# A change to a kernel

A Trainium2 kernel in raw Bass. Each change is traced through the code before it is run; then its result is given, and at the end why.

## The inputs

From the reference program:

~~~python
D_MODEL = 1024
BATCH = 1
SEQ = 256
DEPTH = 2
CTX_LEN = 256
GRID_W = 64
N_MIXERS = 2
N_HEADS = 8
HEAD_DIM = 64
V_DIM = 2 * HEAD_DIM
QK_WIDTH = N_HEADS * 2 * HEAD_DIM
V_WIDTH = N_HEADS * V_DIM
ROPE_THETA = 10000.0
ROPE_PAIRS = HEAD_DIM // 4
N_FOURIER_GROUPS = 4
FOURIER_GROUP = D_MODEL // N_FOURIER_GROUPS
D_FF = 2816
N_MOD = 9
Q_BLOCK = 128
EPS = 1e-6
N_ATTN_LAYERS = (DEPTH + N_MIXERS - 1) // N_MIXERS
N_FOURIER_LAYERS = DEPTH // N_MIXERS
DEPTH_2 = 1
CHUNK = 64
SB_BLOCK = 128
SB_HEADS = 8
SB_HEAD_DIM = 64
SB_WIDTH = SB_HEADS * SB_HEAD_DIM
RET_HEADS = 8
RET_QK_DIM = 64
RET_V_DIM = 128
RET_QK_WIDTH = RET_HEADS * RET_QK_DIM
RET_V_WIDTH = RET_HEADS * RET_V_DIM
IN_COLS = 3 * SB_WIDTH + 2 * RET_QK_WIDTH + 2 * RET_V_WIDTH
N_BRANCHES = 2
ROPE_BASE = 10000.0
N_GROUPS = 4
EXPERTS_PER_GROUP = 4
N_EXPERTS = N_GROUPS * EXPERTS_PER_GROUP
TOP_K_IN_GROUP = 2
D_FF_EXPERT = 512
_drawn_inputs = setup_inputs
def setup_inputs(seed=0):
    out = dict(first_inputs(seed))
    for name, value in second_inputs(seed + 1).items():
        if name != "x":
            out[name + "_2"] = value
    return out
def setup_inputs(seed=0):
    import zlib
    import numpy as np
    out = dict(_drawn_inputs(seed))
    spreads = {}
    factors = {'attn_q_g': 3.68,
     'attn_k_g': 4.026,
     'attn_lam_q1': 3.816,
     'attn_lam_k1': 5.071,
     'attn_lam_q2': 3.929,
     'attn_lam_k2': 8.0,
     'norm_mix_g_2': 2.679,
     'b_gate_2': 6.304,
     'ret_norm_g_2': 5.062,
     'norm_ffn_g_2': 3.184,
     'b_group_router_2': 4.149,
     'b_expert_router_2': 4.061,
     'norm_final_g_2': 2.841}
    for name, (base, spread) in spreads.items():
        noise = np.random.default_rng([zlib.crc32(name.encode()), seed]).standard_normal(out[name].shape)
        drawn = base * np.exp(spread * noise) if base else spread * noise
        out[name] = __import__('jax').numpy.asarray(drawn.astype(out[name].dtype))
    for name, factor in factors.items():
        out[name] = (out[name] * factor).astype(out[name].dtype)
    return out
~~~

## The kernel

This version passes the check below. Parts that the changes do not touch are left out, as marked.

~~~python
from contextlib import ExitStack
import numpy as np
import concourse.bass as bass
from concourse import mybir
F32 = mybir.dt.float32
F32R = mybir.dt.float32r
ALU = mybir.AluOpType
ACT = mybir.ActivationFunctionType
AX_X = mybir.AxisListType.X
P = 128
D = 1024
KD = D // P
SEQ = 256
CTX = 256
BOTH = SEQ + CTX
X_COLS = slice(CTX, BOTH)
# ... lines 17 to 22 left out
THIRDS = (8, 8, 6)
# ... lines 24 to 66 left out
XG_SLOTS = 4 * P
# ... lines 68 to 101 left out
SKEW = TURN - LINE
NORM_W = BOTH + TURN // 4
H_COLS = slice(CTX - LINE // 4, BOTH - LINE // 4)
SHIFT_COLS = 2
X_SHIFT = slice(CTX, BOTH + SHIFT_COLS)
N_COLS_LATE = SEQ + SHIFT_COLS
# ... lines 108 to 145 left out
    before = (i[:, None] < i[None, :]).astype(np.float32)
    put("keep", np.concatenate([before, np.ones((P, P)), before], 1))
    put("first", np.tile(np.array([4.0, 3.0, 2.0, 1.0]), (P, 1)))
# ... lines 149 to 197 left out
def phases():
    table, r = {}, 0
    for name, rounds, nk in stream():
        table[name] = (r, rounds, nk)
        r += rounds
    return table
def stream():
    def ffn(name):
        for t, size in enumerate(THIRDS):
# ... lines 207 to 217 left out
    yield "sbq", 1, KD
    yield "sbk", 1, KD
    yield "rq", 1, KD
    yield "sbv", 1, KD
    yield "rk", 1, KD
    yield "rv", 2, KD
    yield "gates", 4, KD
    yield "sbout", 2, 4
    yield "rg", 2, KD
    yield "retout", 2, KD
    yield "wout", 2, KD
def build(nc, t, out):
# ... lines 230 to 234 left out
    with ExitStack() as ctx:
# ... lines 236 to 256 left out
        nhi = sb("nhi", KD * NORM_W, F32R, at=nhi_at + SKEW)
        nlo = sb("nlo", KD * BOTH, F32R, at=nlo_at + SKEW)
        ring_lo = sb("ring_lo", KD * BOTH, F32R, at=nlo_at)
        assert nhi_at % TURN == nlo_at % TURN == PHASE
        assert SKEW + 4 * (CTX + SEQ + SHIFT_COLS) <= 4 * NORM_W and SKEW <= TURN
# ... lines 262 to 306 left out
        x_rstd = [sb(f"x_rstd{i}", 4 * BOTH, at=at) for i, at in enumerate((region, region + 4 * KD * BOTH))]
# ... lines 308 to 315 left out
        A = At(region)
# ... lines 317 to 339 left out
        A = At(region)
# ... lines 341 to 347 left out
        A = At(region)
        sbq = A("sbq", 4 * SEQ)
        sbk = A("sbk", 4 * SEQ)
        sbv = A("sbv", 2 * 512)
        rq = A("rq", 4 * SEQ)
        rk = A("rk", 4 * SEQ)
        rvt = A("rvt", 2 * D)
        rg = A("rg", KD * SEQ)
        gates = A("gates", 16 * SEQ)
# ... lines 357 to 364 left out
        A = At(region)
# ... lines 366 to 376 left out
        order = A("order", 4, mybir.dt.int32)
# ... lines 378 to 389 left out
        def bank(b, n=512, first=0, parts=slice(0, P)):
            return ps[parts, 512 * b + first:512 * b + first + n]
# ... lines 392 to 436 left out
        def x_half(x):
            return x[:, :].rearrange("p (k n) -> p k n", k=KD)[:, :, X_COLS]
# ... lines 439 to 487 left out
        split_no = {i: q for q, i in enumerate(SPLIT)}
# ... lines 489 to 537 left out
        def chunk(x, c, width=None, part=slice(0, BOTH)):
            width = width or (NORM_W if x is nhi else BOTH)
            w = (part.stop if part.stop is not None else width) - (part.start or 0)
            return x[:, bass.ds(c * width + (part.start or 0), w)]
# ... lines 542 to 567 left out
        def tok(T):
            return slice(BOTH - T, BOTH)
# ... lines 570 to 602 left out
        def shift_column(rest):
            return nhi[:, :].rearrange("p (k n) -> p k n", k=KD)[:, :, BOTH + rest:BOTH + rest + 1]
# ... lines 605 to 607 left out
        S = {}
# ... lines 609 to 612 left out
        for name in ("in_lam", "v_done", "qk_summed", "in_dft", "in_dec0", "in_dec1", "ro_scaled", "in_router", "router_scaled",
# ... lines 614 to 619 left out
                     "rs_done", "rw_done", "ro_done", "ro_spread", "ro_sq", "ro_ss", "ro_var", "ro_rstd", "ro_full", "ro_hi", "ro_lo",
# ... lines 621 to 641 left out
        beside0 = ph["rq"][0]
# ... lines 643 to 646 left out
        def _(sp):
            def mod_unit(l, m, dst, landed_):
                sp.dma_start(dst.rearrange("p (k n) -> p k n", k=KD), k128(t["w_mod"][l])[:, :, bass.ds(m * MOD_W, MOD_W)]).then_inc(landed_, 16)
            def slab(r, u, nk, src, first=False):
                if not first:
                    sp.wait_ge(lo_ready, U * (r - 1) + u + 1)
                sp.dma_start(raw[:, u * SLOT:u * SLOT + nk * P].rearrange("p (k n) -> p k n", k=nk), src).then_inc(landed[u], 16)
            def cols_of(w, c):
                return k128(w)[:, :, bass.ds(c * P, P)]
            def first_slab(u):
                slab(0, u, KD, cols_of(t["ffn1_w_gu"][0], u // 2 + (D_FF // P if u % 2 else 0)), first=True)
            def first_unit(m):
                mod_unit(0, UNIT_ORDER[m], mod_early[m][:, :], slot_landed[m])
            for i, src in enumerate((t["ctx"], t["x"])):
# ... lines 661 to 719 left out
            def ffn(name, w_gu, w_d, mods=False, ahead=None):
                at = 0
                for th, size in enumerate(THIRDS):
# ... lines 723 to 726 left out
                    for i0, i1 in zip(cuts, cuts[1:]):
                        if r0 + i0 == 0:
                            continue
                        def up(i):
                            for u in range(U):
                                slab(i + r0, u, KD, cols_of(w_gu, 2 * i + (at + u // 2 + (D_FF // P if u % 2 else 0))))
# ... lines 733 to 742 left out
                    for i in range(rounds):
                        for u in range(U):
# ... lines 745 to 747 left out
                            slab(r0 + i, u, size, k128(w_d[at * P:(at + size) * P, :])[:, :, c * P:(c + 1) * P])
# ... lines 749 to 752 left out
            def plain(name, w, c0, nk=KD, after=None):
                r0, rounds, _ = ph[name]
                for i in range(rounds):
                    for u in range(U):
                        c = c0 + U * i + u
                        slab(r0 + i, u, nk, k128(w)[:, :, c * P:(c + 1) * P])
                        if after:
                            after(U * i + u)
# ... lines 761 to 771 left out
            for i, name in enumerate(("attn_lam_q1", "attn_lam_k1", "attn_lam_q2", "attn_lam_k2")):
# ... lines 773 to 788 left out
            for name, c0 in (("sbq", 0), ("sbk", 4), ("rq", 12), ("sbv", 8), ("rk", 16), ("rv", 20)):
# ... lines 790 to 800 left out
            sp.wait_ge(evacuated, 4 * ph["sbq"][0])
# ... lines 802 to 807 left out
            plain("gates", t["w_gate_2"][0], 0, after=decays("gates"))
            plain("sbout", t["w_sb_out_2"][0], 0, 4, after=decays("sbout"))
            plain("rg", w, 28, after=decays("rg"))
            plain("retout", t["w_ret_out_2"][0], 0)
# ... lines 812 to 817 left out
            def group_at(p, ready):
                sp.wait_ge(S["rt_order"], ready)
                groups[p] = sp.value_load(order[0:1, p:p + 1], min_val=0, max_val=N_GROUPS - 1)
# ... lines 821 to 856 left out
        def _(act):
# ... lines 858 to 862 left out
            def split_hi(r, u, nk, wait_done=True):
# ... lines 864 to 866 left out
                nc.scalar.activation(hi[:, u * SLOT:u * SLOT + nk * P], raw[:, u * SLOT:u * SLOT + nk * P], ACT.Copy).then_inc(hi_ready, 1)
            def plain(name, side=None, squares=None, mods=None, late=None):
                r0, rounds, nk = ph[name]
                def body(i, last):
                    for u in range(U):
                        if mods is not None:
                            if i == u == 0:
                                mod_scale(r0 - mods, 0, r0 - mods)
                            if U * i + u + 1 < U * rounds:
                                mod_scale(r0 - mods + i + (u + 1) // U, (u + 1) % U, r0 - mods + i)
                        if squares and i == 0 and u == 0:
                            nc.scalar.activation(rootc[:, :], epsc[:, :], ACT.Sqrt)
                        n_k = next_nk(name) if last else nk
                        final = squares and last and u == U - 1
                        if n_k and not final:
                            split_hi(i + (r0 + 1), u, n_k)
                        if squares:
                            square(squares[0], squares[1], U * i + u, U * (r0 + i) + u + 1)
                        if late:
                            late_hi(late, U * i + u)
                        if n_k and final:
                            split_hi(i + (r0 + 1), u, n_k)
                        if side:
                            side(U * i + u)
                if side or squares or mods is not None:
                    for i in range(rounds):
                        body(i, i == rounds - 1)
                else:
                    run(act, rounds, body)
# ... lines 896 to 911 left out
            def hidden_pair(r, p, T, j, split0, split1):
# ... lines 913 to 916 left out
                nc.scalar.activation(chunk(hhi, j, part=tok(T)), hf[:, p * BOTH:p * BOTH + T], ACT.Copy).then_inc(hhi_ready, 1)
                split1()
            def late_hi(late, k):
                s, gain, set_ = late
                if s == FOURIER_NORM:
                    nc.scalar.activation(xf[:, k * SEQ:(k + 1) * SEQ], chunk(xs, k, part=X_COLS), ACT.Copy, scale=gain(k)).then_inc(S["xf_ready"], 1)
# ... lines 923 to 925 left out
                nc.scalar.activation(chunk(nhi, k, part=X_COLS), chunk(xs, k, part=X_COLS), ACT.Copy, scale=gain(k)).then_inc(nhi_ready, 1)
# ... lines 927 to 934 left out
            def ffn(name, T, squares=None, mods=False, late=None):
                for th, size in enumerate(THIRDS):
                    key = f"{name}.up{th}"
                    r0, rounds, nk = ph[key]
                    def up(i, last):
                        n_k = next_nk(key) if last else nk
# ... lines 941 to 964 left out
                    plain(f"{name}.down{th}", squares=squares if th == len(THIRDS) - 1 else None,
                          mods=0 if mods and th < len(THIRDS) - 1 else None, late=late if th == len(THIRDS) - 1 else None,
                          side=(lambda c: row_copy(BATCH_COPY_AT[U * ph[f"{name}.down{th}"][0] + c])
                                if U * ph[f"{name}.down{th}"][0] + c in BATCH_COPY_AT else None) if mods else None)
            def square(s, T, k, after):
# ... lines 970 to 975 left out
                nc.scalar.activation(sq[:, (k % 2) * BOTH:(k % 2) * BOTH + T], chunk(xs, k, part=tok(T)), ACT.Square).then_inc(sq_ready, 1)
# ... lines 977 to 996 left out
            for i, junk in enumerate((sq, nt, sg, hf)):
# ... lines 998 to 1032 left out
            ffn("l0f1", BOTH, squares=(1, BOTH), mods=True)
# ... lines 1034 to 1098 left out
            def o_hi(h):
                act.wait_ge(S["on_turned"], h + 1)
                nc.scalar.activation(chunk(nhi, h, part=slice(0, SEQ)), bank(TURN_BANK[h % TILES], SEQ), ACT.Copy, scale=gqk[:, 0:1]).then_inc(S["on_hi"], 1)
# ... lines 1102 to 1134 left out
            plain("wo", squares=(2, SEQ), late=mod_late(2, 0, 2))
            norm_root(2, SEQ)
            ffn("l0f2", SEQ, squares=(3, SEQ), late=mod_late(3, 2, 0))
            norm_root(3, SEQ)
            ffn("l1f1", SEQ, squares=(4, SEQ), late=mod_late(FOURIER_NORM, 2, 1))
# ... lines 1140 to 1155 left out
            plain("fourier", squares=(5, SEQ), late=mod_late(5, 2, 2))
            norm_root(5, SEQ)
            ffn("l1f2", SEQ, squares=(6, SEQ), late=(6, lambda k: col("norm_mix", k), None))
            norm_root(6, SEQ)
            def rows_hi(k):
                act.wait_ge(nt_ready, scaled_before(6) + k + 1)
                nc.scalar.activation(chunk(nhi, k, part=slice(0, SEQ)), nt[:, (k % 2) * BOTH:(k % 2) * BOTH + SEQ], ACT.Copy).then_inc(nhi_ready, 1)
            plain("sbq", side=lambda c: rows_hi(c - 1) if c else None)
            plain("sbk", side=lambda c: rows_hi(U + c - 1))
            rows_hi(KD - 1)
            def beside(T):
                for c in range(4):
                    if T == SBO_AT[c]:
                        act.wait_ge(S["sbo_done"], c + 1)
                        nc.scalar.activation(chunk(nhi, c, part=X_COLS), bank(6, SEQ), ACT.Copy).then_inc(S["sb_hi"], 1)
# ... lines 1171 to 1187 left out
                if 0 <= b < KD:
                    act.wait_ge(evacuated, U * ph["gates"][0] + 2 * b + 2)
                    g = gates[:, 2 * b * SEQ:2 * (b + 1) * SEQ]
# ... lines 1191 to 1195 left out
                if 0 <= c < KD:
                    if c == 0:
                        act.wait_ge(evacuated, U * ph["rg"][0])
                    act.wait_ge(slab_done, U * ph["rg"][0] + c + 1)
                    nc.scalar.activation(rg[:, c * SEQ:(c + 1) * SEQ], bank(c % U, SEQ), ACT.Silu).then_inc(evacuated, 1)
# ... lines 1201 to 1203 left out
            def ret_hi(h):
                act.wait_ge(S["mix_full"], h + 1)
                nc.scalar.activation(chunk(nhi, h, part=X_COLS), yr[:, h * SEQ:(h + 1) * SEQ], ACT.Copy).then_inc(S["ro_hi"], 1)
            for name in ("rq", "sbv", "rk", "rv", "gates", "sbout", "rg"):
# ... lines 1208 to 1210 left out
            def mix_hi(c):
                act.wait_ge(S["gate_raw"], c + 1)
                nc.scalar.activation(chunk(nhi, c, part=slice(0, SEQ)), gates[:, c * SEQ:(c + 1) * SEQ], ACT.Copy).then_inc(S["mix_hi"], 1)
            plain("retout", side=mix_hi)
# ... lines 1215 to 1304 left out
        def _(dve):
# ... lines 1306 to 1311 left out
            def split_lo(r, u, nk):
                dve.wait_ge(hi_ready, U * r + u + 1)
                s = slice(u * SLOT, u * SLOT + nk * P)
# ... lines 1315 to 1325 left out
            def plain(name, evac, mods=None, side=None, squares=None, late=None, first=None):
                r0, rounds, nk = ph[name]
                def body(i, last):
                    for u in range(U):
                        if mods is not None:
                            mod_job(i + r0 - mods, u)
                        dve.wait_ge(slab_done, U * i + (U * r0 + u + 1))
                        evac(u, U * i + u)
                        if late and U * i + u:
                            late_lo(late, U * i + u - 1)
                        if squares and U * i + u >= 2:
                            add_square(squares[0], squares[1], U * i + u - 1)
                        if first:
                            first(U * i + u)
                        n_k = next_nk(name) if last else nk
                        if n_k and not (squares and last and u == U - 1):
                            split_lo(i + (r0 + 1), u, n_k)
                        if side:
                            side(U * i + u)
                if mods is not None or side or squares or first:
                    for i in range(rounds):
                        body(i, i == rounds - 1)
                else:
                    run(dve, rounds, body)
            def late_lo(late, k):
                s, gain, set_ = late
# ... lines 1352 to 1354 left out
                v.scalar_tensor_tensor(out=chunk(nlo, k, part=X_COLS), in0=chunk(xs, k, part=X_COLS), scalar=gain(k),
                                       in1=chunk(nhi, k, part=X_COLS).bitcast(F32), op0=ALU.mult, op1=ALU.subtract).then_inc(nlo_ready, 1)
            def late_norm(late, name):
                late_lo(late, KD - 1)
                late_split(name)
                norm_var(late[0], SEQ)
# ... lines 1361 to 1363 left out
            def rows_pairs(name, evac, side=None, before=None):
                r0, rounds, nk = ph[name]
                for i in range(rounds):
                    for p in range(2):
# ... lines 1368 to 1371 left out
                        for u in (2 * p, 2 * p + 1):
                            split_lo(i + (r0 + 1), u, nk if i < rounds - 1 else next_nk(name))
# ... lines 1374 to 1412 left out
            def hidden_pair(r, p, T, h, j, split0, split1):
# ... lines 1414 to 1421 left out
                v.tensor_tensor(chunk(hlo, j, part=tok(T)), f, chunk(hhi, j, part=tok(T)).bitcast(F32), ALU.subtract).then_inc(hlo_ready, 1)
                split1()
            def hidden_pair_late(r, p, h, j, split0, split1):
# ... lines 1425 to 1428 left out
                v.reduce_sum(bcol[:, 2 * p:2 * p + 2], pair[:, :, SEQ:SEQ + SHIFT_COLS], AX_X)
# ... lines 1430 to 1442 left out
            def ffn(name, T, gate, squares, mods=False, late=None):
                for th, size in enumerate(THIRDS):
                    key = f"{name}.up{th}"
                    r0, rounds, nk = ph[key]
                    def up(i, last):
                        n_k = next_nk(key) if last else nk
# ... lines 1449 to 1471 left out
                    plain(f"{name}.down{th}", add_to_x(T, gate), mods=0 if mods and th < len(THIRDS) - 1 else None,
                          squares=(squares, T) if th == len(THIRDS) - 1 else None, late=late if th == len(THIRDS) - 1 else None,
# ... lines 1474 to 1487 left out
            def add_to_x(T, gate):
                def evac(u, c):
                    g = gate(c)
                    for i, (col_, at) in enumerate(zip(g, (T - SEQ, 0))):
# ... lines 1492 to 1532 left out
            def take_mod(sets, l, b0, b1, last=True):
                for i, (k, cond) in enumerate(sets):
# ... lines 1535 to 1540 left out
            def gain_cols(sets, l, s, signal=None):
                for i, (k, _) in enumerate(sets):
# ... lines 1543 to 1577 left out
            def first_take(batch):
                k0, n = batch_units(batch)
                dve.wait_ge(mod_first_done, batch + 1)
                for c in range(2):
                    ins = v.tensor_tensor(modc[:, 72 * c:72 * c + 2 * KD].rearrange("p (a k) -> p a k", a=2)[:, :, k0:k0 + n],
                                          modps[:, 2 * k0:2 * k0 + 2 * n, c].rearrange("p (a k) -> p a k", a=2),
                                          cols[:, B_MOD:B_MOD + 2 * KD].rearrange("p (a k) -> p a k", a=2)[:, :, k0:k0 + n], ALU.add)
                ins.then_inc(mod_copied, 1)
                dve.wait_ge(mod_copied, batch + 1)
                for c in range(2):
                    ins = v.scalar_tensor_tensor(out=acol[:, 24 * c + k0:24 * c + k0 + n], in0=modc[:, 72 * c + KD + k0:72 * c + KD + k0 + n], scalar=1.0,
                                                 in1=cols[:, VEC["norm_g"] + k0:VEC["norm_g"] + k0 + n], op0=ALU.add, op1=ALU.mult)
# ... lines 1590 to 1651 left out
            for i, name in enumerate(("q_g", "k_g")):
# ... lines 1653 to 1733 left out
            def o_lo(h):
                dve.wait_ge(S["on_hi"], h + 1)
                v.scalar_tensor_tensor(out=chunk(nlo, h, part=slice(0, SEQ)), in0=bank(TURN_BANK[h % TILES], SEQ), scalar=gqk[:, 0:1],
                                       in1=chunk(nhi, h, part=slice(0, SEQ)).bitcast(F32), op0=ALU.mult, op1=ALU.subtract).then_inc(S["on_lo"], 1)
# ... lines 1738 to 1775 left out
            plain("wo", add_to_x(SEQ, gates_of((0,), 1)), squares=(2, SEQ), late=mod_late(2, 0, 2))
            late_norm(mod_late(2, 0, 2), "wo")
            dve.wait_ge(rstd_ready, 3)
            ffn("l0f2", SEQ, gates_of((0,), 2), 3, late=mod_late(3, 2, 0))
# ... lines 1780 to 1801 left out
            plain("fourier", add_to_x(SEQ, gates_of((2,), 1)), squares=(5, SEQ), late=mod_late(5, 2, 2))
# ... lines 1803 to 1805 left out
            ffn("l1f2", SEQ, gates_of((2,), 2), 6, late=mix_late)
            late_norm(mix_late, "l1f2.down2")
            dve.wait_ge(rstd_ready, 7)
            def rows_lo(k):
                dve.wait_ge(nhi_ready, splits_before(7) + k + 1)
                v.tensor_tensor(chunk(nlo, k, part=slice(0, SEQ)), nt[:, (k % 2) * BOTH:(k % 2) * BOTH + SEQ],
                                chunk(nhi, k, part=slice(0, SEQ)).bitcast(F32), ALU.subtract).then_inc(nlo_ready, 1)
            def rows_norm(k):
                if k >= 2:
                    dve.wait_ge(nlo_ready, splits_before(7) + k - 1)
                v.scalar_tensor_tensor(out=nt[:, (k % 2) * BOTH:(k % 2) * BOTH + SEQ], in0=chunk(xs, k, part=X_COLS), scalar=col("norm_mix", k),
# ... lines 1817 to 1830 left out
            def gate_in(u, c):
                v.tensor_scalar(gates[:, bass.ds(c * SEQ, SEQ)], bank(u, SEQ), cols[:, bass.ds(c + VEC["b_gate"], 1)], None, ALU.add).then_inc(evacuated, 1)
            plain("sbq", scaled_chunks_of(sbq), side=rows_norm)
            plain("sbk", scaled_chunks_of(sbk), side=lambda c: rows_norm(U + c))
            rows_lo(KD - 1)
            keep2 = const("keep").unsqueeze(1).to_broadcast([P, 2, DEC_W])
            def beside(T):
                for c in range(4):
                    if T == SBO_LO_AT[c]:
                        dve.wait_ge(S["sb_hi"], c + 1)
                        v.tensor_tensor(chunk(nlo, c, part=X_COLS), bank(6, SEQ), chunk(nhi, c, part=X_COLS).bitcast(F32), ALU.subtract).then_inc(S["sb_lo"], 1)
# ... lines 1842 to 1854 left out
                if T in ROT_AT:
                    j = ROT_AT.index(T)
                    for i, x in enumerate((rq, rk)):
# ... lines 1858 to 1893 left out
            def ret_gate(h):
                y = yr[:, h * SEQ:(h + 1) * SEQ]
                dve.wait_ge(S["ro_scaled"], h + 1)
                dve.wait_ge(evacuated, U * ph["rg"][0] + h + 1)
                v.tensor_tensor(y, y, rg[:, h * SEQ:(h + 1) * SEQ], ALU.mult).then_inc(S["mix_full"], 1)
            def ret_lo(h):
                dve.wait_ge(S["ro_hi"], h + 1)
                v.tensor_tensor(chunk(nlo, h, part=X_COLS), yr[:, h * SEQ:(h + 1) * SEQ], chunk(nhi, h, part=X_COLS).bitcast(F32), ALU.subtract).then_inc(S["ro_lo"], 1)
            def gated(first):
                def evac(u, c):
                    g = gates[:, (first + c) * SEQ:(first + c + 1) * SEQ]
# ... lines 1905 to 1907 left out
            def beside_phase(name):
                return lambda c: beside(beside_at(name) + c)
            def rows_side(name):
                return lambda c: beside(beside_at(name) + 2 * c + 1)
            plain("rq", scaled_chunks_of(rq), side=beside_phase("rq"))
            rows_pairs("sbv", rows_of(sbv, 512), side=rows_side("sbv"))
            plain("rk", chunks_of(rk), side=beside_phase("rk"))
            rows_pairs("rv", rows_of(rvt, D), side=rows_side("rv"))
            plain("gates", gate_in, side=beside_phase("gates"))
            plain("sbout", gated(0), side=beside_phase("sbout"))
            plain("rg", lambda u, c: None, side=beside_phase("rg"))
# ... lines 1919 to 1921 left out
            def mix_lo(c):
                dve.wait_ge(S["mix_hi"], c + 1)
                v.tensor_tensor(chunk(nlo, c, part=slice(0, SEQ)), gates[:, c * SEQ:(c + 1) * SEQ], chunk(nhi, c, part=slice(0, SEQ)).bitcast(F32),
                                ALU.subtract).then_inc(S["mix_lo"], 1)
            def mix(c):
                dve.wait_ge(evacuated, U * ph["retout"][0] + c + 1)
                g = gates[:, c * SEQ:(c + 1) * SEQ]
                v.tensor_tensor(g, g, gates[:, (KD + c) * SEQ:(KD + c + 1) * SEQ], ALU.add).then_inc(S["gate_raw"], 1)
# ... lines 1930 to 1935 left out
            plain("retout", gated(KD), first=mix)
# ... lines 1937 to 1973 left out
            link(v.scalar_tensor_tensor(out=key, in0=bank(0, 4, 8), scalar=8.0, in1=const("first"), op0=ALU.mult, op1=ALU.add))
# ... lines 1975 to 1981 left out
            v.tensor_copy(order[:, 0:1], most).then_inc(S["rt_order"], 1)
# ... lines 1983 to 1997 left out
            v.tensor_copy(order[:, 3:4], fewest).then_inc(S["rt_order"], 1)
# ... lines 1999 to 2026 left out
            v.scalar_tensor_tensor(out=order[:, 1:3], in0=tn("mid", 2), scalar=tn("high", 1), in1=tn("mid", 2), op0=ALU.is_ge, op1=ALU.add).then_inc(S["rt_order"], 1)
# ... lines 2028 to 2100 left out
            for b in (3, 2):
                y_lo(b)
            for n in range(2):
                for h in range(2):
                    dve.wait_ge(S["sc_done"], 2 + 2 * n + h + 1)
                    x = x_tok[:, h * D + n * 512:h * D + (n + 1) * 512]
                    v.tensor_tensor(x, x, bank(2 * h + n), ALU.add).then_inc(S["x_added"], 1)
            inverse(tn("ss", 8)[:, 0:4].rearrange("p (q h) -> p h q", h=2), 12)
            dve.wait_ge(rstd_ready, 9)
            for h in range(2):
                v.scalar_tensor_tensor(out=out_t[:, h * D:(h + 1) * D], in0=x_tok[:, h * D:(h + 1) * D], scalar=tn("rstd", 2)[:, h:h + 1],
                                       in1=gfin[:, :], op0=ALU.mult, op1=ALU.mult).then_inc(S["fin_out"], 1)
        @block.tensor
        def _(pe):
            def w_hi(u, k):
                return hi[:, u * SLOT + k * P:u * SLOT + (k + 1) * P]
            def w_lo(u, k):
                return lo[:, u * SLOT + k * P:u * SLOT + (k + 1) * P]
            def ready(r, u, first=False):
                pe.wait_ge(lo_ready, U * r + u + 1)
                if not first:
                    pe.wait_ge(evacuated, U * (r - 1) + u + 1)
            def rest_of(T, part):
# ... lines 2124 to 2137 stand in the diff
                for u in range(2):
                    ready(r, u, first)
                for k in range(nk):
                    chunk_ready(k)
                    h_, l_ = chunk(xh, k, part=part), chunk(xl, k, part=part_lo)
                    for u in range(2):
                        pe.matmul(bank(u, T), w_hi(u, k), h_, start=(k == 0), stop=False)
                        pe.matmul(bank(u, n_lo), w_hi(u, k), l_, start=False, stop=False)
                        ins = pe.matmul(bank(u, T), w_lo(u, k), h_, start=False, stop=(k == nk - 1))
                        if k == nk - 1:
                            ins.then_inc(slab_done, 1)
            def rows_pairs(name, T, side=None):
                r0, rounds, _ = ph[name]
                def two_slabs(x, p, k):
                    return x[:, 2 * p * SLOT:2 * (p + 1) * SLOT].rearrange("p (u n) -> p u n", u=2)[:, :, k * P:(k + 1) * P]
                for i in range(rounds):
                    for p in range(2):
                        ready(r0 + i, 2 * p + 1)
                        for b in range(T // P):
                            part = slice(b * P, (b + 1) * P)
                            o = bank(2 * p + b // 2, 2 * P, 2 * P * (b % 2)).rearrange("p (u n) -> p u n", u=2)
                            for k in range(KD):
                                h_, l_ = chunk(nhi, k, part=part), chunk(nlo, k, part=part)
                                pe.matmul(o, h_, two_slabs(hi, p, k), start=(k == 0), stop=False)
                                pe.matmul(o, h_, two_slabs(lo, p, k), start=False, stop=False)
                                ins = pe.matmul(o, l_, two_slabs(hi, p, k), start=False, stop=(k == KD - 1))
                            if b == T // P - 1:
                                ins.then_inc(slab_done, 2)
                            if side:
                                side(2 * i + p, b)
            def rounds_of(i0, i1, body):
                if i1 - i0 > 1:
                    with pe.Fori(i0, i1) as i:
# ... lines 2171 to 2177 stand in the diff
                        if chunk_ready and first and u < 2:
# ... lines 2179 to 2185 stand in the diff
                    for i in range(rounds):
                        body(i, i == 0)
                elif chunk_ready:
                    body(0, True)
                    rounds_of(1, rounds, body)
                else:
                    rounds_of(first, rounds, body)
                if squares:
                    norm_sum(*squares)
            def unit_rows(m):
                batch = row_batch(m)
                first_m, n = batch_units(batch)
                q = m - first_m
                _, _, w, landed_, at = row_unit(m)
                pe.wait_ge(landed_, at)
                if q == 0 and bank_freed(batch):
                    pe.wait_ge(mod_rows_copied, bank_freed(batch))
                for k in range(KD):
                    j = k % ROW_TILES
                    first = 32 * k + 2 * (ROW_BATCH - 1 - q)
                    ins = pe.matmul(bank(BATCH_BANK[batch], MOD_W, 0, slice(32 * j, 32 * j + 32)), csil_rows[:, first:first + 32],
                                    w[:, k * MOD_W:(k + 1) * MOD_W], start=(q == 0 and k < ROW_TILES), stop=(q == n - 1 and k >= ROW_TILES))
                if q == n - 1:
# ... lines 2209 to 2249 left out
            def ffn(name, T, norm, mods=False, squares=None):
                n_up, part_up = (N_COLS_LATE, X_SHIFT) if T == SEQ else (T, tok(T))
                xh, xl = (nhi, nlo) if T == SEQ else (wide_hi, wide_lo)
                part_down = H_COLS if T == SEQ else tok(T)
                for th, size in enumerate(THIRDS):
                    r0, rounds, nk = ph[f"{name}.up{th}"]
                    def up(i, first=False):
                        for u in range(U):
                            if first and u < 2:
                                if u == 0:
                                    first_pair(r0, nk, n_up, xh, xl, part_up, late(norm))
                            else:
                                slab(i + r0, u, nk, n_up, xh, xl, part_up)
# ... lines 2263 to 2272 left out
                    r0, rounds, nk = ph[f"{name}.down{th}"]
                    for i in range(rounds):
                        for u in range(U):
                            c = U * i + u
                            if c < 2:
                                if c == 0:
                                    first_pair(r0, nk, T, hhi, hlo, part_down, lambda k: pe.wait_ge(hlo_ready, h_at[0] + k + 1))
                            else:
                                slab(r0 + i, u, nk, T, hhi, hlo, part_down)
# ... lines 2282 to 2284 left out
                if squares:
                    norm_sum(*squares)
# ... lines 2287 to 2294 left out
            def late(s):
                def chunk_ready(k):
                    if k == 4:
                        norm_sum(s, SEQ)
                    pe.wait_ge(nlo_ready, splits_before(s) + k + 1)
                return chunk_ready
# ... lines 2301 to 2321 left out
            def chunks(u, ks):
                for k in ks:
                    h_, l_ = chunk(wide_hi, k, part=tok(BOTH)), chunk(wide_lo, k, part=tok(BOTH))
                    pe.matmul(bank(u), w_hi(u, k), h_, start=(k == 0), stop=False)
                    pe.matmul(bank(u), w_hi(u, k), l_, start=False, stop=False)
                    ins = pe.matmul(bank(u), w_lo(u, k), h_, start=False, stop=(k == KD - 1))
# ... lines 2328 to 2422 left out
            plain("k", BOTH, wide_hi, wide_lo, chunk_ready=k_chunk, side=k_side)
# ... lines 2424 to 2446 left out
            def value_half(i):
# ... lines 2448 to 2457 left out
                for k in range(4 * part, 4 * part + 4):
                    h_, l_ = (chunk(x, k, part=slice(b * P, (b + 1) * P)) for x in (wide_hi, wide_lo))
                    pe.matmul(o, h_, two_slabs(hi, k), start=(k == 0), stop=False)
                    pe.matmul(o, h_, two_slabs(lo, k), start=False, stop=False)
                    ins = pe.matmul(o, l_, two_slabs(hi, k), start=False, stop=(k == KD - 1))
# ... lines 2463 to 2528 left out
            def wo_pair(u0, k):
# ... lines 2530 to 2534 left out
                h_, l_ = chunk(nhi, k, part=slice(0, SEQ)), chunk(nlo, k, part=slice(0, SEQ))
                for u in range(u0, u0 + 2):
                    pe.matmul(bank(u, SEQ), w_hi(u, k), h_, start=(k == 0), stop=False)
                    pe.matmul(bank(u, SEQ), w_hi(u, k), l_, start=False, stop=False)
                    ins = pe.matmul(bank(u, SEQ), w_lo(u, k), h_, start=False, stop=(k == KD - 1))
# ... lines 2540 to 2593 left out
                    pe.matmul(o, yt[:, tc * SPEC_W + 2 * P::2 * SPEC_W], token_waves(tc, 0, SEQ), start=(tc == 0), stop=False)
                for k in range(2):
                    at = SPEC_W * k + 2 * P
                    ins = pe.matmul(o[:, 0:1], shift16[:, 2 * k::4], dft[:, at:at + 1], start=False, stop=(k == 1))
                ins.then_inc(S["f_done"], 1)
            pe.wait_ge(S["in_dft"], 16)
            pe.wait_ge(evacuated, U * ph["fourier"][0] - 2)
            over_width(0)
            over_width(1)
            token_sums()
            over_width(2)
            pe.wait_ge(evacuated, U * ph["fourier"][0])
            over_width(3)
            over_tokens(0)
            over_tokens(1)
            edges()
            over_tokens(2)
            over_tokens(3)
            def f_chunk(k):
                if k == FOURIER_GROUPS:
                    pe.wait_ge(S["in_dft"], 48)
                g, turned = k % FOURIER_GROUPS, k // FOURIER_GROUPS
                pe.wait_ge(S["f_hi"], 2 * g + 1 + turned)
# ... lines 2617 to 2624 stand in the diff
                return pe.matmul(bank(o, P, SEQ), k_[s, c * SEQ + P:(c + 1) * SEQ], q_[s, c * SEQ + P:(c + 1) * SEQ], start=True, stop=True)
            def beside(T):
                for c in range(4):
                    if T == SBO_AT[c]:
                        pe.wait_ge(S["lk_done"], 2 * c + 2)
                        if c == 0:
                            pe.wait_ge(evacuated, U * ph["rk"][0])
                        for j in range(2):
                            h = 2 * c + j
                            w = wk(3)[:, j * DEC_W:(j + 1) * DEC_W]
                            o = slice(64 * j, 64 * j + 64)
                            pe.matmul(bank(6, SEQ, parts=o), sbv[:, h * 64:h * 64 + 64], w[:, 0:SEQ], start=True, stop=False)
                            ins = pe.matmul(bank(6, P, P, parts=o), sbv[:, 512 + h * 64:512 + h * 64 + 64], w[:, SEQ:DEC_W], start=False, stop=True)
                        ins.then_inc(S["sbo_done"], 1)
                for c in range(4):
                    if T == Z_AT[c]:
                        if c == 0:
                            pe.wait_ge(evacuated, U * ph["rq"][0])
                        if c >= 2:
                            pe.wait_ge(S["rot_done"], 4 * (c - 1))
                        for j in range(2):
                            ins = pair_scores(4 + j, sbk, sbq, j, c)
                        ins.then_inc(S["z_done"], 1)
# ... lines 2648 to 2657 left out
                if T in ROT_AT:
# ... lines 2659 to 2663 left out
                    for i, x in enumerate((rq, rk)):
                        pe.matmul(bank(4 + i, SEQ), const("rot32"), x[:, j * SEQ:(j + 1) * SEQ], start=True, stop=True).then_inc(S["rot_ps"], 1)
                for p in range(HEAD_PAIRS):
                    if T == RET_AT + 2 * p + 1:
                        if p == 0:
                            pe.wait_ge(evacuated, U * ph["gates"][0])
# ... lines 2670 to 2678 left out
                    if T == RET_AT + 2 * p:
                        if p == 0:
                            pe.wait_ge(S["rot_done"], 8)
                        else:
                            pe.wait_ge(S["rw_done"], p)
                        for j in range(2):
                            ins = pair_scores(4 + j, rk, rq, j, p)
                        ins.then_inc(S["rs_done"], 1)
                if T == RET_SUM_AT:
                    pe.wait_ge(S["ro_sq"], HEAD_PAIRS)
                    for h in range(HEADS):
                        ins = pe.matmul(bank(6, SEQ, parts=tile_of(h)), tile_sums(h), ret_sq[:, h * SEQ:(h + 1) * SEQ], start=(h < TILES), stop=(h >= TILES))
                    ins.then_inc(S["ro_ss"], 1)
                for b in range(HEAD_BATCHES):
                    if T == SPREAD_AT[b]:
                        if b == 0:
                            pe.wait_ge(S["ro_rstd"], 1)
                        else:
                            pe.wait_ge(S["ro_scaled"], b * TILES)
                        for h in range(b * TILES, (b + 1) * TILES):
                            pe.matmul(bank(4 + h % TILES, SEQ), tile_rows(h), rstd[tile_of(h), 0:SEQ], start=True, stop=True).then_inc(S["ro_spread"], 1)
            def beside_phase(name):
                return lambda c: beside(beside_at(name) + c)
# ... lines 2702 to 2717 stand in the diff
                pe.wait_ge(evacuated, U * ph["wout"][0] + k + 1)
                q = k // 2
                if k % 2 == 0 and q >= 2:
                    pe.wait_ge(S["xt_lo"], q - 1)
                x = chunk(xs, k, part=X_COLS)
                for h in range(2):
                    ins = pe.transpose(turned_pair(q)[:, k % 2, h], x[:, h * P:(h + 1) * P], const("ident"))
                if k % 2:
                    ins.then_inc(S["xt_turned"], 1)
                for h in range(2):
                    ins = pe.matmul(bank(6 + h, 20), x[:, h * P:(h + 1) * P], wr[:, 20 * k:20 * k + 20], start=(k == 0), stop=(k == KD - 1))
# ... lines 2729 to 2735 stand in the diff
            before, ones = const("keep", P), const("ones")
            pe.matmul(bank(0, 12), before, group[:, 4:16], start=True, stop=False)
            pe.matmul(bank(0, 12), ones, group[:, 0:12], start=False, stop=False)
            pe.matmul(bank(0, 4, 8), ones, group[:, 4:8], start=False, stop=True).then_inc(S["rt_counts"], 1)
            def gather(k, first):
                n0, n = (0, SLOTS_FIRST) if first else (SLOTS_FIRST, SEQ + HALF)
                o = bank(4 + k % 4, n)
                if not first:
                    pe.wait_ge(S["g_lo"], max(KD + k - 3, KD))
                elif k >= 4:
                    pe.wait_ge(S["g_lo"], k - 3)
                for j, u in enumerate((uhi, ulo)):
                    for h in range(2):
                        ins = pe.matmul(o, u[:, h * D + k * P:h * D + (k + 1) * P], pmat[:, h * SLOTS + n0:h * SLOTS + n0 + n],
                                        start=(j == h == 0), stop=(j == h == 1))
                ins.then_inc(S["g_ps"], 1)
            def turn_places():
                pe.wait_ge(S["rt_place"], 4)
                pe.wait_ge(S["g_lo"], KD - 1)
                for b in range(5):
                    for h in range(2):
                        ins = pe.transpose(ps[:, 4 * 512 + b * SEQ + h * P:4 * 512 + b * SEQ + (h + 1) * P], pmat[:, h * SLOTS + b * P:h * SLOTS + (b + 1) * P].bitcast(F32), const("ident"))
                ins.then_inc(S["sm_ps"], 1)
# ... lines 2759 to 2765 left out
            def up_slab(t_, c, b_):
                i = up_index(t_, c, b_)
                h_, l_ = slab_split(i)
                for b in blocks_in(t_, b_):
# ... lines 2770 to 2774 left out
                    for j in range(2):
                        k = 2 * (c % 4) + j
                        xh, xl = (x[:, k * XG_SLOTS + b * P:k * XG_SLOTS + (b + 1) * P] for x in (xghi, xglo))
                        pe.matmul(o, xh, h_[:, j * 512:(j + 1) * 512], start=(k == 0), stop=False)
                        pe.matmul(o, xh, l_[:, j * 512:(j + 1) * 512], start=False, stop=False)
                        ins = pe.matmul(o, xl, h_[:, j * 512:(j + 1) * 512], start=False, stop=(k == KD - 1))
# ... lines 2781 to 2793 left out
            def down_slab(t_, c, b_):
                i = down_index(t_, c, b_)
                h_, l_ = slab_split(i)
                e = t_ % IN_GROUP
                for b in blocks_in(t_, b_):
                    xh, xl = (mh_of(n, t_, b)[:, c * P:(c + 1) * P] for n in range(2))
                    for n in range(2):
                        o, w = bank(Y_BANK[b] + n), slice(n * 512, (n + 1) * 512)
                        pe.matmul(o, xh, h_[:, w], start=(e == c == 0), stop=False)
                        pe.matmul(o, xh, l_[:, w], start=False, stop=False)
                        ins = pe.matmul(o, xl, h_[:, w], start=False, stop=(e == c == 3))
# ... lines 2805 to 2929 left out
~~~

## The check

Each version is built for the chip and then run in the instruction-level simulator with its race detector on. The run must end, and the outputs must be finite and agree with the reference within bounds. A version can fail by a data race, a semaphore race, a deadlock, NaN or inf, wrong values, a read of memory that it has not written, or a refusal by the build. The simulator fills memory that was never written with NaN and refuses most reads of bytes that still belong to an earlier tile.

## Change 1, to the kernel above

~~~diff
--- before.py
+++ after.py
@@ -2124,14 +2124,15 @@
                 if T != N_COLS_LATE:
                     return T, part
                 return SEQ, slice(part.start, part.start + SEQ)
-            def slab(r, u, nk, T, xh, xl, part, first=False):
+            def slab(r, u, nk, T, xh, xl, part, first=False, wider=0):
                 n_lo, part_lo = rest_of(T, part)
                 ready(r, u, first)
                 for k in range(nk):
-                    h_, l_ = chunk(xh, k, part=part), chunk(xl, k, part=part_lo)
-                    pe.matmul(bank(u, T), w_hi(u, k), h_, start=(k == 0), stop=False)
+                    more = SHIFT_COLS if k < wider else 0
+                    h_, l_ = chunk(xh, k, part=slice(part.start, part.stop + more)), chunk(xl, k, part=part_lo)
+                    pe.matmul(bank(u, T + more), w_hi(u, k), h_, start=(k == 0), stop=False)
                     pe.matmul(bank(u, n_lo), w_hi(u, k), l_, start=False, stop=False)
-                    ins = pe.matmul(bank(u, T), w_lo(u, k), h_, start=False, stop=(k == nk - 1))
+                    ins = pe.matmul(bank(u, T + more), w_lo(u, k), h_, start=False, stop=(k == nk - 1))
                 ins.then_inc(slab_done, 1)
             def first_pair(r, nk, T, xh, xl, part, chunk_ready, first=False):
                 n_lo, part_lo = rest_of(T, part)
@@ -2171,7 +2172,7 @@
                         body(i)
                 elif i1 > i0:
                     body(i0)
-            def plain(name, T=SEQ, xh=nhi, xl=nlo, part=None, squares=None, chunk_ready=None, side=None, first=0):
+            def plain(name, T=SEQ, xh=nhi, xl=nlo, part=None, squares=None, chunk_ready=None, side=None, first=0, wider=0):
                 r0, rounds, nk = ph[name]
                 def body(i, first=False):
                     for u in range(U):
@@ -2179,7 +2180,7 @@
                             if u == 0:
                                 first_pair(r0, nk, T, xh, xl, part or tok(T), chunk_ready)
                         else:
-                            slab(i + r0, u, nk, T, xh, xl, part or tok(T))
+                            slab(i + r0, u, nk, T, xh, xl, part or tok(T), wider=wider)
                         if side:
                             side(U * i + u)
                 if side:
@@ -2617,8 +2618,8 @@
                 pe.wait_ge(S["f_lo"], FOURIER_GROUPS + 2 * g + 1 + turned)
             plain("fourier", xh=hhi, xl=hlo, part=H_COLS, chunk_ready=f_chunk)
             ffn("l1f2", SEQ, 5)
-            plain("sbq", chunk_ready=late(6))
-            plain("sbk")
+            plain("sbq", chunk_ready=late(6), wider=2)
+            plain("sbk", wider=2)
             def pair_scores(o, k_, q_, j, c):
                 s = slice(64 * j, 64 * j + 64)
                 pe.matmul(bank(o, SEQ), k_[s, c * SEQ:c * SEQ + P], q_[s, c * SEQ:(c + 1) * SEQ], start=True, stop=True)
@@ -2702,16 +2703,16 @@
             normal = slice(0, SEQ)
             def rows_side(name):
                 return lambda c, b: beside(beside_at(name) + 2 * c + 1) if b else None
-            plain("rq", part=X_COLS, side=beside_phase("rq"))
+            plain("rq", part=X_COLS, side=beside_phase("rq"), wider=2)
             pe.wait_ge(nlo_ready, splits_before(7) + KD)
             rows_pairs("sbv", SEQ, side=rows_side("sbv"))
-            plain("rk", part=normal, side=beside_phase("rk"))
+            plain("rk", part=normal, side=beside_phase("rk"), wider=2)
             rows_pairs("rv", SEQ, side=rows_side("rv"))
-            plain("gates", part=normal, side=beside_phase("gates"))
+            plain("gates", part=normal, side=beside_phase("gates"), wider=2)
             pe.wait_ge(S["sb_lo"], 4)
-            plain("sbout", part=X_COLS, side=beside_phase("sbout"))
-            plain("rg", part=normal, side=beside_phase("rg"))
-            plain("retout", part=X_COLS, chunk_ready=lambda k: pe.wait_ge(S["ro_lo"], k + 1))
+            plain("sbout", part=X_COLS, side=beside_phase("sbout"), wider=2)
+            plain("rg", part=normal, side=beside_phase("rg"), wider=2)
+            plain("retout", part=X_COLS, chunk_ready=lambda k: pe.wait_ge(S["ro_lo"], k + 1), wider=2)
             def chunk_rows(k):
                 if k == 0:
                     pe.wait_ge(S["router_scaled"], 1)
@@ -2729,7 +2730,7 @@
                     if k == KD - 1:
                         ins.then_inc(S["rt_ps"], 1)
             plain("wout", part=slice(0, SEQ), chunk_ready=lambda k: pe.wait_ge(S["mix_lo"], k + 1),
-                  side=lambda c: chunk_rows(c - 1) if c else None)
+                  side=lambda c: chunk_rows(c - 1) if c else None, wider=2)
             chunk_rows(KD - 1)
             pe.wait_ge(S["rt_onehot"], 1)
             group = tn("group", 16)
~~~

### Trace

1. The diff, in order.
   - `slab` gains `wider`. For chunks `k < wider`, the high operand covers `part.start .. part.stop + 2` and the output is `bank(u, T + 2)`. The low operand is unchanged.
   - `plain` gains `wider` and hands it to `slab` only, not to `first_pair`.
   - `sbq` and `sbk` get `wider=2` with the default part.
   - `rq`, `rk`, `gates`, `sbout`, `rg` and `retout` get `wider=2`. The part is `X_COLS` for `rq`, `sbout` and `retout`, and `normal = slice(0, SEQ)` for `rk`, `gates` and `rg`.
   - `wout` gets `wider=2` with `slice(0, SEQ)`.
   - No semaphore, allocation or count is altered.

2. Addresses. With SEQ = CTX = 256, BOTH = 512 and `SHIFT_COLS` = 2. `X_COLS` is 256..511, so the widened read covers 256..513. `normal` is 0..255, so the widened read covers 0..257. `chunk` takes its stride from `NORM_W` for nhi, and an explicit stop only sets the count, so chunk 1 is still found at NORM_W + start. `NORM_W` is BOTH + TURN // 4, and the assert `SKEW + 4 * (CTX + SEQ + SHIFT_COLS) <= 4 * NORM_W` leaves room for columns 512 and 513. The access stays inside its chunk.

3. PSUM. Does the extra width damage accumulation? For u = 0, k = 0 the first matmul starts on 258 columns and the low-activation one adds to 256. The `w_lo` one then adds to 258. k = 1 repeats this with start=False, and k = 2..7 use 256. Columns 256 and 257 of the bank hold a partial sum that the evacuations, `bank(u, SEQ)`, do not read. 258 fp32 is 1032 bytes, inside the 2 KiB bank. The next `rows_pairs` group in columns 256..511 of a bank begins with start=(k == 0), which overwrites. The Trainium skill's PSUM page says a starting matmul clears the bits of the whole bank on the quadrants written, and this is as before. The 256 wanted results are unchanged.

4. Are columns 512 and 513 written before `sbq` reads them? In `ffn("l1f2", SEQ, 5)` the part is `X_SHIFT` = 256..513 of nhi, over all eight chunks with width `N_COLS_LATE` = 258. That earlier phase already reads these same columns, so their bytes exist. `rows_hi` writes only 0..255, disjoint from 256..513. `sbq`, `sbk` and `rq` therefore close. The operand type is the same F32R, and the `ffn` matmuls use the same widths, so no new operand form appears.

5. `first_pair` in `sbq`, `retout` and `wout` is not widened: slabs 0 and 1 keep 256, and slabs 2 onward widen. By then the first pair has waited for every chunk.

6. The parts starting at 0 need a different test. Slabs of `rk` now read columns 256 and 257 of nhi chunks 0 and 1, which belong to the `X_COLS` half. Who writes that half during those phases? On ACT, `beside` has `act.wait_ge(S["sbo_done"], c + 1)` then `nc.scalar.activation(chunk(nhi, c, part=X_COLS), bank(6, SEQ), ACT.Copy).then_inc(S["sb_hi"], 1)`. For c = 0 it writes columns 256..511 of chunk 0, and for c = 1 the same of chunk 1. Both overlap the new reads.

7. When does it run? PE increments `sbo_done` in `beside(T)` at `SBO_AT[c]`. For c = 0 it first waits `evacuated >= U * ph["rk"][0]`, that is, all of `sbv` evacuated. That wait can be met no earlier than the end of `sbv`. The upper end is `pe.wait_ge(S["sb_lo"], 4)` before `sbout`. The four writes therefore fall in the stretch `rk`, `rv`, `gates`. Before the change, all of these PE phases read only 0..255, so ACT could refill the other half freely. The values of `SBO_AT` are in omitted lines.

8. A concrete trip, taking the first SBO to fall after slab u = 0 of `rk`. PE issues the bank 6 matmuls, which increment `sbo_done` to 1. PE then enters slab 1: `ready` waits `lo_ready` and `evacuated >= U*(r-1)+2`. Neither count depends on ACT's `sb_hi`. PE reads chunk 0 columns 0..257 while ACT, released by `sbo_done`, writes chunk 0 columns 256..511. No PE wait on `sb_hi` or `sb_lo` stands between them. The same holds for any c < 2 placed in `rk` or `gates` before a further slab.

9. Could another chain close it? DVE waits `sb_hi >= c + 1` at `SBO_LO_AT[c]`, and later DVE evacuations then imply the ACT write is done. `ready` waits only for the evacuation of the slab four back, so it covers slabs well after the SBO but not the next one. If SBO 0 and 1 both stood early enough in `rv`, whose `rows_pairs` reads stay at 0..255, that chain could cover `gates`. The explicit `evacuated` wait at c = 0 adds something over the slabs' own waits mainly when the first SBO is in early `rk`, since slab 3 of `rk` already waits for the last `sbv` slab. This points to `rk` without proving it.

10. A correction to the direction considered in step 8: the write-after-read order matters as well. A widened slab issued before the SBO precedes `sbo_done` on the in-order PE, because matmuls complete in program order. Only slabs after the SBO are open.

11. `rg`: `sb_lo >= 4` has been waited, so the SBO writes are over. The other writer is `ret_hi(h)`, which writes chunk h `X_COLS` after `mix_full`. `ret_gate(h)` needs `evacuated >= U * ph["rg"][0] + h + 1`. For h = 0 that is met once `rg` slab 0 is evacuated, while slabs 1..7 of `rg` still read chunk 0 columns 256 and 257. If `ret_hi` is issued beside `rg`, this is a second unordered pair. If it is issued after ACT has evacuated slab 7, it is closed. The call site is omitted.

12. `sbout` and `retout` read 256..513 behind the waits for `sb_lo` and `ro_lo`, and columns 512..513 have no writer there. `wout` reads 0..257: `mix_hi` is waited by the first pair, and the `X_COLS` half was last written by `ret_hi`, whose `ro_lo` the `retout` first pair waited for. Both close.

13. Weighing. Values are unaffected, since the extra columns are never consumed. No bank overflows and no semaphore count moves. The exposed point is the two columns of the `X_COLS` half read by `rk`, `gates` and possibly `rg` while ACT refills chunks 0 and 1. The printed `ready` waits do not order the slab that follows an SBO. The forecast is a data race, with the doubt resting on the unseen `SBO_AT`.

Verdict before the run: it fails with a data race (chance of passing: 22 in 100).

### Result

The version failed with a data race.

~~~text
RaceCondition: Single-core race (core 0)
WRITE(nhi_53) without proper synchronization with prior op READ(nhi_53) which is PE instruction #8519, but this WRITE is only synchronized with PE instructions through #8512.
Prior Instruction I-17368 :  PE Matmult out=[dt.float32@ps_set+1024:[[4096, 128], [1, 258]]] in=[dt.float32r@nhi_53_set:[[4608, 128], [1, 258]], dt.float32r@lo_51_set+2048:[[4096, 128], [1, 128]]] start_tensor_calc=False stop_tensor_calc=False tile_size=(128, 128) tile_position=(0, 0) 
Current Instruction I-4518 : ACT Activation wait:S[sbo_done]>=1 out=[dt.float32r@nhi_53_set+256:[[4608, 128], [1, 256]]] in=[dt.float32@ps_set+3072:[[4096, 128], [1, 256]], 0, 1, 0] func=ActivationFunctionType.Copy  update:S[sb_hi]++1
~~~

## Trying a fix

Step 8 found this. PE read #8519 is u = 2, k = 0, 258 columns of `nhi_53` from 0; ACT's write at +256, released by `sbo_done` >= 1, is ordered only through #8512. `rk` and `gates` must keep to `normal`; step 11's likely twin, `rg`, too.

~~~diff
--- before.py
+++ after.py
@@ -2707,10 +2707,10 @@
             pe.wait_ge(nlo_ready, splits_before(7) + KD)
             rows_pairs("sbv", SEQ, side=rows_side("sbv"))
-            plain("rk", part=normal, side=beside_phase("rk"), wider=2)
+            plain("rk", part=normal, side=beside_phase("rk"))
             rows_pairs("rv", SEQ, side=rows_side("rv"))
-            plain("gates", part=normal, side=beside_phase("gates"), wider=2)
+            plain("gates", part=normal, side=beside_phase("gates"))
             pe.wait_ge(S["sb_lo"], 4)
             plain("sbout", part=X_COLS, side=beside_phase("sbout"), wider=2)
-            plain("rg", part=normal, side=beside_phase("rg"), wider=2)
+            plain("rg", part=normal, side=beside_phase("rg"))
             plain("retout", part=X_COLS, chunk_ready=lambda k: pe.wait_ge(S["ro_lo"], k + 1), wider=2)
             def chunk_rows(k):
~~~

Three phases that run while ACT may refill the `X_COLS` half read only columns 0..255 again, so no slab after an SBO touches those bytes. `sbq`, `sbk`, `rq`, `sbout`, `retout` and `wout` stay wider. No count or space changes. The remaining risk is a left-out writer of columns 512 and 513, or of 256 and 257 during `wout`, which the first race could have hidden. That risk looks small. Chance of passing: 86 in 100.

The patched version passed the check.

The pass confirms that the three dropped `wider=2` arguments cure the race; the patched version was not run on a chip. They give up the widening in three of nine phases. "must keep to `normal`" is too strong: the printed `beside` refills chunks 0 to 3 only. "no slab after an SBO touches those bytes" is false: `sbout` reads them behind `sb_lo`. `gates` and `rg` rest on left-out lines, and neither of these two edits is proven alone.

## Why change 1 failed

The deciding rule, that an overlapping read and write of two engines need an order, comes from the message. Before the change these phases read only 0..255, disjoint from ACT's refill. On a chip the race likely harms nothing (not run). By `lhsT.T @ rhs`, the racing columns feed only PSUM columns 256 and 257, which the printed `bank(u, SEQ)` evacuations skip. `chunks_of` is left out.

The trace in hindsight. The forecast was right and by the real cause. Steps 6 to 8 decided it. Step 12 names the wrong semaphore: the `wout` first pair waits for `mix_lo`, which DVE increments only after waiting for `mix_hi`, so that order still holds. Step 8 assumed the SBO after slab u = 0. The message's pair is in bank 2, seven PE instructions after #8512, so the SBO likely follows slab u = 1. Steps 7 to 9 rested on the omitted `SBO_AT`; the result settles that a widened slab follows the first SBO. Step 11's second pair, `rg` against `ret_hi`, depends on an omitted call site and was not run to a report; the patched version does not have it, since `rg` is no longer widened. Step 12's `wout` stays widened and passes.

To carry over. When a read is widened into a neighbouring part of a shared buffer, look for every engine that writes that part, chunk by chunk, and check that a wait orders each overlapping write with the read, even if the extra results are never used.
